# A change to a kernel

A Trainium2 kernel in Tile. Each change is traced through the code before it is run; then its result is given, and at the end why.

## The inputs

From the reference program:

~~~python
D_MODEL = 2048
BATCH = 1
SEQ = 256
DEPTH = 1
CTX_LEN = 256
GRID_W = 64
N_MIXERS = 3
MIXER_NA = 0
MIXER_GMLP = 1
MIXER_CONV = 2
NA_HEADS = 16
HEAD_DIM = D_MODEL // NA_HEADS
WIN_H = 8
WIN_W = 16
QROWS = 2
GM_WIDTH = 2 * D_MODEL
GM_GROUPS = 16
GM_GROUP_DIM = GM_WIDTH // GM_GROUPS
GM_CHUNK = 128
FFN_DIM = 5504
N_MOD = 6
EPS = 1e-6
kernel_name = 'hybrid_na_gmlp_shortconv_dit_block'
_drawn_inputs = setup_inputs
def setup_inputs(seed: int = 0) -> dict:
    key = jax.random.key(seed)
    keys = iter(jax.random.split(key, 40))
    def nrm(shape, s):
        return jax.random.normal(next(keys), shape, jnp.float32) * s
    d = D_MODEL
    n_na = len(range(MIXER_NA, DEPTH, N_MIXERS))
    n_gm = len(range(MIXER_GMLP, DEPTH, N_MIXERS))
    n_sc = len(range(MIXER_CONV, DEPTH, N_MIXERS))
    return {
        'x': nrm((BATCH, SEQ, d), 1.0),
        'c': nrm((BATCH, d), 1.0),
        'ctx': nrm((BATCH, CTX_LEN, d), 1.0),
        'c_ctx': nrm((d,), 1.0),
        'norm_mix_g': 1.0 + nrm((DEPTH, d), 0.1),
        'norm_ffn_g': 1.0 + nrm((DEPTH, d), 0.1),
        'w_ada': nrm((DEPTH, d, N_MOD * d), 0.5 * d ** -0.5),
        'b_ada': nrm((DEPTH, N_MOD * d), 0.02),
        'na_w_qkv': nrm((n_na, d, 3 * d), d ** -0.5),
        'na_q_g': 1.0 + nrm((n_na, HEAD_DIM), 0.1),
        'na_k_g': 1.0 + nrm((n_na, HEAD_DIM), 0.1),
        'na_rpb': nrm((n_na, NA_HEADS, 2 * WIN_H - 1, 2 * WIN_W - 1), 0.2),
        'na_w_o': nrm((n_na, d, d), d ** -0.5),
        'gm_w_in': nrm((n_gm, d, 2 * GM_WIDTH), d ** -0.5),
        'gm_v_g': 1.0 + nrm((n_gm, GM_WIDTH), 0.1),
        'gm_w_s': nrm((n_gm, GM_GROUPS, GM_CHUNK, GM_CHUNK), GM_CHUNK ** -0.5),
        'gm_b_s': 1.0 + nrm((n_gm, GM_GROUPS, GM_CHUNK), 0.1),
        'gm_w_out': nrm((n_gm, GM_WIDTH, d), GM_WIDTH ** -0.5),
        'sc_w_in': nrm((n_sc, d, 3 * d), d ** -0.5),
        'sc_conv_w': nrm((n_sc, 3, d), 3 ** -0.5),
        'sc_w_out': nrm((n_sc, d, d), d ** -0.5),
        'ffn_w_up': nrm((DEPTH, d, 2 * FFN_DIM), d ** -0.5),
        'ffn_conv_w': nrm((DEPTH, 3, 2 * FFN_DIM), 3 ** -0.5),
        'ffn_conv_b': nrm((DEPTH, 2 * FFN_DIM), 0.02),
        'ffn_w_down': nrm((DEPTH, FFN_DIM, d), FFN_DIM ** -0.5),
    }
def setup_inputs(seed=0):
    import zlib
    import numpy as np
    out = dict(_drawn_inputs(seed))
    spreads = {}
    factors = {'norm_mix_g': 8.0,
     'b_ada': 3.006,
     'na_q_g': 8.0,
     'na_k_g': 8.0,
     'na_rpb': 8.0,
     'ffn_conv_b': 24.931,
     'norm_ffn_g': 4.387}
    for name, (base, spread) in spreads.items():
        noise = np.random.default_rng([zlib.crc32(name.encode()), seed]).standard_normal(out[name].shape)
        drawn = base * np.exp(spread * noise) if base else spread * noise
        out[name] = __import__('jax').numpy.asarray(drawn.astype(out[name].dtype))
    for name, factor in factors.items():
        out[name] = (out[name] * factor).astype(out[name].dtype)
    return out
~~~

## The kernel

This version passes the check below. Lines that stand in the diff are not repeated here, as marked.

~~~python
# ... lines 1 to 3 stand in the diff
from concourse import mybir
from concourse._compat import with_exitstack
from concourse.masks import make_identity
F32 = mybir.dt.float32
F32R = mybir.dt.float32r
AF = mybir.ActivationFunctionType
ALU = mybir.AluOpType
AX = mybir.AxisListType
P = 128
D = 2048
T = 256
KD = D // P
NH = 16
HD = 128
GRID = 64
WIN = 16
# ... lines 20 to 26 stand in the diff
S_CW = 162
S_CB = S_CW + 3 * 2 * KF
S_END = S_CB + 2 * KF
@with_exitstack
def block_kernel(
    ctx: ExitStack,
    tc: tile.TileContext,
    xT: bass.AP,
    ctxT: bass.AP,
    small: bass.AP,
    rpb: bass.AP,
    w_ada: bass.AP,
    w_qkv: bass.AP,
    w_o: bass.AP,
    w_up: bass.AP,
    w_down: bass.AP,
    out: bass.AP,
):
    nc = tc.nc
    cp = ctx.enter_context(tc.tile_pool(name="cp", bufs=1))
    wp = ctx.enter_context(tc.tile_pool(name="wp", bufs=1))
    big = ctx.enter_context(tc.tile_pool(name="big", bufs=1))
    ps = ctx.enter_context(tc.tile_pool(name="ps", bufs=1, space=bass.MemoryType.PSUM))
    dp = ctx.enter_context(tc.tile_pool(name="dp", bufs=1, space=bass.MemoryType.DRAM))
    def pj():
        return ps.tile([P, CH], F32, tag="pj", name="pj", bufs=6)
    def ms():
        return ps.tile([P, CH], F32, tag="ms", name="ms", bufs=2)
    sm = cp.tile([P, S_END], F32, name="sm")
    nc.sync.dma_start(sm, small)
    ident = cp.tile([P, P], F32, name="ident")
    make_identity(nc, ident)
    ones = cp.tile([P, P], F32, name="ones")
    nc.gpsimd.memset(ones, 1.0)
    mhalf = cp.tile([P, 4], F32, name="mhalf")
    nc.gpsimd.memset(mhalf, -0.5)
    sel = cp.tile([P, 2], F32, name="sel")
    nc.vector.tensor_copy(sel, ident[:, 0:2])
    for g in range(1, 4):
        nc.vector.tensor_add(sel, sel, ident[:, 32 * g : 32 * g + 2])
    maskt = cp.tile([P, GRID], F32, name="maskt")
    nc.gpsimd.memset(maskt, 0.0)
    for half in range(2):
        rows = slice(GRID * half, GRID * half + GRID)
        lo = maskt[rows, 0 : GRID - WIN]
        nc.gpsimd.affine_select(
            out=lo, in_=lo, pattern=[[1, GRID - WIN]], compare_op=ALU.is_ge, fill=NEG,
            base=WIN // 2, channel_multiplier=-1,
        )
        hi = maskt[rows, WIN:GRID]
        nc.gpsimd.affine_select(
# ... lines 78 to 87 stand in the diff
    kg = sm[:, S_KG : S_KG + 1]
    shT = cp.tile([P, KD, 2], F32, name="shT")
    gsT = cp.tile([P, KD, 2], F32, name="gsT")
    g1T = cp.tile([P, KD], F32, name="g1T")
    sh2T = cp.tile([P, KD], F32, name="sh2T")
    gs2T = cp.tile([P, KD], F32, name="gs2T")
# ... lines 94 to 115 stand in the diff
        r = pool.tile([P, 4], F32, tag=name + "r", name=name + "r", bufs=2)
        t = pool.tile([P, 4], F32, tag=name + "t", name=name + "t", bufs=2)
        nc.gpsimd.tensor_tensor(out=r[:, :n], in0=v, in1=mhalf[:, :n], op=ALU.pow)
        nc.vector.tensor_mul(t[:, :n], r[:, :n], r[:, :n])
        nc.vector.tensor_mul(t[:, :n], t[:, :n], v)
        nc.vector.tensor_scalar(
            out=t[:, :n], in0=t[:, :n], scalar1=-0.5, scalar2=1.5, op0=ALU.mult, op1=ALU.add
# ... lines 123 to 135 stand in the diff
        )
        r = rsqrt_newton(pool, v[:, :nb], nb, name)
# ... lines 138 to 333 stand in the diff
                nc.tensor.matmul(sp, qh[:, h4, tq], kl[:, h4, :], start=False, stop=False)
# ... lines 335 to 448 stand in the diff
        )
        nc.vector.scalar_tensor_tensor(
            out=y[:, 1:], in0=z[:, : T - 1], scalar=sm[:, cw : cw + 1], in1=y[:, 1:],
            op0=ALU.mult, op1=ALU.add,
        )
        nc.vector.scalar_tensor_tensor(
            out=y[:, : T - 1], in0=z[:, 1:], scalar=sm[:, cw + 2 : cw + 3], in1=y[:, : T - 1],
# ... lines 456 to 491 stand in the diff
    import concourse.tile as _tile
    from concourse import mybir as _mybir
    from concourse.bass_utils import run_bass_kernel_spmd as _run
    a = {k: _np.asarray(v) for k, v in inputs.items()}
    def cols(v):
        return _np.asarray(v).reshape(-1, P).T
    c2 = _np.stack([cols(a["c"][0]), cols(a["c_ctx"])], axis=2).reshape(P, 2 * KD)
    cw = _np.stack([cols(a["ffn_conv_w"][0, i]) for i in range(3)], axis=2).reshape(P, -1)
    small = _np.concatenate(
        [
            c2, cols(a["norm_mix_g"][0]), cols(a["norm_ffn_g"][0]), cols(a["b_ada"][0]),
            cols(a["na_q_g"][0]), cols(a["na_k_g"][0]), cw, cols(a["ffn_conv_b"][0]),
        ],
        axis=1,
# ... lines 506 to 512 stand in the diff
    nc = _bacc.Bacc("TRN2", target_bir_lowering=False, num_devices=1)
    args = [
        nc.dram_tensor(k, v.shape, _mybir.dt.from_np(v.dtype), kind="ExternalInput").ap()
# ... lines 516 to 522 stand in the diff
~~~

## The check

Each version is built for the chip and then run in the instruction-level simulator with its race detector on. The run must end, and the outputs must be finite and agree with the reference within bounds. A version can fail by a data race, a semaphore race, a deadlock, NaN or inf, wrong values, a read of memory that it has not written, or a refusal by the build. The simulator fills memory that was never written with NaN and refuses most reads of bytes that still belong to an earlier tile. Tile gives a tile its slot at its first write; tiles of one tag take their slots in the order in which the code first writes them, while other ready work may be reordered; a deadlock over slots is found when the kernel is built. The race detector takes semaphore waits and drains, with what follows from them, as order. Queue order serves between TensorE's matmuls and transposes, except in the row-tile case below; on another engine it does not order a compute instruction's write after an earlier compute instruction's read, whatever the distance. It also counts as data races, when nothing orders them, two engines on one PSUM bank and 32-partition quadrant, reads included; two matmuls from different row tiles of one tiling mode into one bank and quadrant; and two Pool instructions in which different Q7 cores both read or both write the same 16 partitions, the cores being counted from each operand's start partition. A wait on an engine's compute instruction covers its earlier compute instructions. Most reads of SBUF or PSUM bytes last written under another tensor's name are refused, padding included.

## Change 1, to the kernel above

~~~diff
--- before.py
+++ after.py
@@ -1,3 +1,4 @@
+from collections import deque
 from contextlib import ExitStack
 import concourse.bass as bass
 import concourse.tile as tile
@@ -20,7 +21,8 @@
 FF = 5504
 KF = FF // P
 CH = 512
-KT = 4
+KT = 2
+WA = 3
 EPS = 1e-6
 NEG = -1e30
 S_C, S_GM, S_GF, S_B, S_QG, S_KG = 0, 32, 48, 64, 160, 161
@@ -78,10 +80,9 @@
             out=hi, in_=hi, pattern=[[-1, GRID - WIN]], compare_op=ALU.is_ge, fill=NEG,
             base=WIN // 2 - 1 - WIN, channel_multiplier=1,
         )
-    s32 = cp.tile([P, KD, 32], F32, name="s32")
-    nc.vector.memset(s32, 0.0)
+    sT = cp.tile([P, KD, 2], F32, name="sT")
     nc.scalar.activation(
-        s32[:, :, 0:2], sm[:, S_C : S_C + 32].rearrange("p (k two) -> p k two", two=2), AF.Silu
+        sT, sm[:, S_C : S_C + 32].rearrange("p (k two) -> p k two", two=2), AF.Silu
     )
     qg = cp.tile([P, 1], F32, name="qg")
     nc.vector.tensor_scalar_mul(qg, sm[:, S_QG : S_QG + 1], HD ** -0.5)
@@ -94,22 +95,25 @@
     g2T = cp.tile([P, KD], F32, name="g2T")
     NDR, REP = 7, 66
     rp = cp.tile([NH * NDR, 31], F32, name="rp")
-    for h in range(NH):
-        nc.sync.dma_start(rp[NDR * h : NDR * h + NDR, :], rpb[h, 4 : 4 + NDR, :])
-    def wload(src, k0, kn, c0, cn):
-        w = wp.tile([P, KT, CH], F32, tag="wr", name="wr", bufs=4)
-        nc.sync.dma_start(
+    nc.scalar.dma_start(rp, rpb)
+    def wload(src, k0, kn, c0, cn, pool=None):
+        if pool:
+            w, eng = pool.tile([P, KT, CH], F32, tag="wa", name="wa", bufs=WA), nc.sync
+        else:
+            w, eng = wp.tile([P, KT, CH], F32, tag="wr", name="wr", bufs=5), nc.sync
+        eng.dma_start(
             w[:, :kn, :cn],
             src[k0 * P : (k0 + kn) * P, c0 : c0 + cn].rearrange("(k p) f -> p k f", p=P),
         )
         return w
-    def wsplit(w, k0, kn, cn):
-        hi = wp.tile([P, 2, CH], F32R, tag="wh", name="wh", bufs=2)
-        lo = wp.tile([P, 2, CH], F32R, tag="wl", name="wl", bufs=2)
-        nc.scalar.copy(hi[:, :kn, :cn], w[:, k0 : k0 + kn, :cn])
+    def wpair(src, k0, kn, c0, cn):
+        w = wload(src, k0, kn, c0, cn)
+        hi = wp.tile([P, KT, CH], F32R, tag="wh", name="wh", bufs=2)
+        lo = wp.tile([P, KT, CH], F32R, tag="wl", name="wl", bufs=2)
+        nc.scalar.copy(hi[:, :kn, :cn], w[:, :kn, :cn])
         nc.vector.tensor_tensor(
-            out=lo[:, :kn, :cn], in0=w[:, k0 : k0 + kn, :cn],
-            in1=hi[:, :kn, :cn].bitcast(F32), op=ALU.subtract,
+            out=lo[:, :kn, :cn], in0=w[:, :kn, :cn], in1=hi[:, :kn, :cn].bitcast(F32),
+            op=ALU.subtract,
         )
         return hi, lo
     def rsqrt_newton(pool, v, n, name):
@@ -123,13 +127,7 @@
         )
         nc.vector.tensor_mul(r[:, :n], r[:, :n], t[:, :n])
         return r[:, :n]
-    def rstd_rows(pool, acc, nb, name):
-        sp = ms()
-        for b in range(nb):
-            nc.tensor.matmul(
-                sp[:, b : b + 1], acc[:, b * P : (b + 1) * P], ones[:, 0:1], start=(b == 0),
-                stop=(b == nb - 1), skip_group_check=True,
-            )
+    def rstd_rows(pool, sp, nb, name):
         v = pool.tile([P, 4], F32, tag=name + "v", name=name + "v")
         nc.vector.tensor_scalar(
             out=v[:, :nb], in0=sp[:, :nb], scalar1=1.0 / D, scalar2=EPS, op0=ALU.mult, op1=ALU.add
@@ -138,196 +136,294 @@
         dg = pool.tile([P, 4, P], F32, tag=name + "d", name=name + "d")
         for b in range(nb):
             nc.vector.tensor_scalar_mul(dg[:, b, :], ident, r[:, b : b + 1])
-        bp = ms()
+        bp = pj()
         nc.tensor.matmul(
             bp[:, : nb * P], ones, dg[:, :nb, :].rearrange("p b t -> p (b t)"), start=True, stop=True
         )
         rb = pool.tile([P, nb * P], F32, tag=name + "b", name=name + "b")
         nc.vector.tensor_copy(rb, bp[:, : nb * P])
         return rb
-    def ada_cols(pool, i, c, dst, bias_only, gcol=None):
-        acc = pool.tile([P, CH], F32, tag="acc", name="acc", bufs=2)
-        for q in range(KD // KT):
-            w = wload(w_ada, q * KT, KT, i * D + c * CH, CH)
-            for k in range(KT):
-                kt = q * KT + k
-                s = s32[:, kt, 0:1]
-                if kt == 0:
-                    nc.vector.tensor_scalar_mul(acc, w[:, k, :], s)
-                else:
-                    nc.vector.scalar_tensor_tensor(
-                        out=acc, in0=w[:, k, :], scalar=s, in1=acc, op0=ALU.mult, op1=ALU.add
-                    )
-        sp = ms()
-        for b in range(4):
-            nc.tensor.matmul(
-                sp[:, b : b + 1], acc[:, b * P : (b + 1) * P], ones[:, 0:1], start=(b == 0),
-                stop=(b == 3), skip_group_check=True,
-            )
-        d = dst[:, 4 * c : 4 * c + 4]
-        nc.vector.tensor_add(d, sp[:, 0:4], sm[:, S_B + i * KD + 4 * c : S_B + i * KD + 4 * c + 4])
-        if not bias_only:
-            nc.vector.scalar_tensor_tensor(
-                out=d, in0=d, scalar=1.0, in1=sm[:, gcol + 4 * c : gcol + 4 * c + 4],
-                op0=ALU.add, op1=ALU.mult,
-            )
-    oT = big.tile([P, NH, T], F32, tag="row", name="oT")
-    hctx = ExitStack()
-    hp = hctx.enter_context(tc.tile_pool(name="hp", bufs=1))
-    hh = hp.tile([P, KD, 2 * T], F32R, name="hh")
-    hl = hp.tile([P, KD, 2 * T], F32R, name="hl")
-    xctx = ExitStack()
-    xp = xctx.enter_context(tc.tile_pool(name="xp", bufs=1))
-    xa = xp.tile([P, KD, 2 * T], F32, name="xa")
-    nc.sync.dma_start(xa[:, :, 0:T], xT.rearrange("(k p) t -> p k t", p=P))
-    nc.sync.dma_start(xa[:, :, T : 2 * T], ctxT.rearrange("(k p) t -> p k t", p=P))
-    rpx = xp.tile([NH * NDR, REP, 31], F32, name="rpx")
-    nc.gpsimd.tensor_copy(rpx, rp.unsqueeze(1).to_broadcast([NH * NDR, REP, 31]))
-    rpd = dp.tile([NH * NDR, REP * 31], F32, name="rpd")
-    nc.scalar.dma_start(rpd, rpx.rearrange("p a b -> p (a b)"))
-    sacc = xp.tile([P, 2 * T], F32, name="sacc")
-    for kt in range(KD):
-        if kt == 0:
-            nc.scalar.activation(sacc, xa[:, kt, :], AF.Square)
-        else:
-            sq = xp.tile([P, 2 * T], F32, tag="sq", name="sq", bufs=2)
-            nc.scalar.activation(sq, xa[:, kt, :], AF.Square)
-            nc.vector.tensor_add(sacc, sacc, sq)
-    rb = rstd_rows(xp, sacc, 4, "x")
-    for kt in range(KD):
-        nc.vector.tensor_mul(xa[:, kt, :], xa[:, kt, :], rb)
-    kps = [pj() for _ in range(4)]
-    qps = [pj() for _ in range(2)]
-    def nat_quarter(psl, q, c0):
-        w = wload(w_qkv, q * KT, KT, c0, CH)
-        for half in range(2):
-            wh, wl = wsplit(w, half * 2, 2, CH)
-            for tt, pt in enumerate(psl):
-                ts = slice(tt * P, (tt + 1) * P)
-                for k in range(2):
-                    kt = q * KT + half * 2 + k
-                    first, last = kt == 0, kt == KD - 1
-                    nc.tensor.matmul(pt, hh[:, kt, ts], wh[:, k, :], start=first, stop=False)
-                    nc.tensor.matmul(pt, hh[:, kt, ts], wl[:, k, :], start=False, stop=False)
-                    nc.tensor.matmul(pt, hl[:, kt, ts], wh[:, k, :], start=False, stop=last)
-    for j in range(KD // KT):
-        blk = slice(4 * j, 4 * j + 4)
-        for which in range(2):
-            ap_ = ms()
-            for q in range(KD // KT):
-                w = wload(w_ada, q * KT, KT, which * D + j * CH, CH)
+    class Pieces(deque):
+        credit = 0.0
+        def tick(self, rate):
+            self.credit += rate
+            while self.credit >= 1.0:
+                self.credit -= 1.0
+                if self:
+                    self.popleft()()
+        def drain(self):
+            while self:
+                self.popleft()()
+    def ahead(pieces, n):
+        pieces = list(pieces)
+        def piece(i):
+            if i == 0:
+                for load, _ in pieces[:n]:
+                    load()
+            if i + n < len(pieces):
+                pieces[i + n][0]()
+            pieces[i][1]()
+        return [lambda i=i: piece(i) for i in range(len(pieces))]
+    ada, side = Pieces(), Pieces()
+    def ada_tasks(pool, i, c, dst, gcol=None):
+        st = {}
+        def load(q):
+            st[q] = wload(w_ada, q * KT, KT, i * D + c * CH, CH, pool)
+        def part(q):
+            def run():
+                if q == 0:
+                    st["acc"] = pool.tile([P, CH], F32, tag="acc", name="acc", bufs=1)
+                acc = st["acc"]
+                w = st[q]
                 for k in range(KT):
-                    nc.tensor.matmul(
-                        ap_[32 * k : 32 * k + 32, :], s32[:, q * KT + k, :], w[:, k, :],
-                        start=(q == 0), stop=(q == KD // KT - 1), tile_position=(0, 32 * k),
-                    )
-            ev = xp.tile([P, CH], F32, tag="ev", name="ev", bufs=2)
-            nc.scalar.copy(ev, ap_)
+                    s = sT[:, q * KT + k, 0:1]
+                    first = q == 0 and k == 0
+                    dst = acc if first else w[:, k, :]
+                    if k == 0:
+                        nc.vector.tensor_scalar_mul(dst, w[:, k, :], s)
+                    else:
+                        nc.scalar.mul(dst, w[:, k, :], s)
+                    if not first:
+                        nc.gpsimd.tensor_add(acc, acc, w[:, k, :])
+                if q == KD // KT - 1:
+                    finish()
+            return run
+        def finish():
             sp = ms()
             for b in range(4):
                 nc.tensor.matmul(
-                    sp[:, 2 * b : 2 * b + 2], ev[:, b * P : (b + 1) * P], sel, start=(b == 0),
-                    stop=(b == 3), skip_group_check=True,
-                )
-            dst = (shT, gsT)[which][:, blk, :]
-            bcol = S_B + which * KD + 4 * j
+                    sp[:, b : b + 1], st["acc"][:, b * P : (b + 1) * P], ones[:, 0:1],
+                    start=(b == 0), stop=(b == 3), skip_group_check=True,
+                )
+            d = dst[:, 4 * c : 4 * c + 4]
+            bc = S_B + i * KD + 4 * c
+            nc.vector.tensor_add(d, sp[:, 0:4], sm[:, bc : bc + 4])
+            if gcol is not None:
+                nc.vector.scalar_tensor_tensor(
+                    out=d, in0=d, scalar=1.0, in1=sm[:, gcol + 4 * c : gcol + 4 * c + 4],
+                    op0=ALU.add, op1=ALU.mult,
+                )
+        return [(lambda q=q: load(q), part(q)) for q in range(KD // KT)]
+    hp = ctx.enter_context(tc.tile_pool(name="hp", bufs=1))
+    hh = hp.tile([P, KD, 2 * T], F32R, tag="hh", name="hh")
+    hls = [hp.tile([P, KD // 2, 2 * T], F32R, tag=f"hl{i}", name=f"hl{i}") for i in range(2)]
+    def hl(kt, t):
+        return hls[kt // (KD // 2)][:, kt % (KD // 2), t]
+    kctx = ExitStack()
+    kv = kctx.enter_context(tc.tile_pool(name="kv", bufs=1))
+    xctx = ExitStack()
+    xp = xctx.enter_context(tc.tile_pool(name="xp", bufs=1))
+    s32 = xp.tile([P, KD, 32], F32, name="s32")
+    nc.vector.memset(s32, 0.0)
+    nc.scalar.copy(s32[:, :, 0:2], sT)
+    xx = big.tile([P, KD, 2 * T], F32, tag="row", name="xx")
+    xl, xc = xx[:, :, :T], xx[:, :, T:]
+    for part in range(4):
+        ks = slice(part * KD // 4, (part + 1) * KD // 4)
+        nc.sync.dma_start(xl[:, ks, :], xT.rearrange("(k p) t -> p k t", p=P)[:, ks, :])
+        nc.sync.dma_start(xc[:, ks, :], ctxT.rearrange("(k p) t -> p k t", p=P)[:, ks, :])
+    rpx = xp.tile([P, 4 * CH], F32, tag="wx", name="rpx", bufs=3)
+    rpv = rpx[: NH * NDR, : REP * 31]
+    nc.gpsimd.tensor_copy(
+        rpv.rearrange("p (a b) -> p a b", b=31), rp.unsqueeze(1).to_broadcast([NH * NDR, REP, 31])
+    )
+    rpd = dp.tile([NH * NDR, REP * 31], F32, name="rpd")
+    nc.scalar.dma_start(rpd, rpv)
+    sacc = None
+    for kt in range(KD):
+        sq = xp.tile([P, 2 * T], F32, tag="sq", name="sq", bufs=2)
+        nc.scalar.activation(sq, xx[:, kt, :], AF.Square)
+        if sacc is None:
+            sacc = sq
+        else:
+            nacc = xp.tile([P, 2 * T], F32, tag="sacc", name="sacc", bufs=2)
+            nc.vector.tensor_add(nacc, sacc, sq)
+            sacc = nacc
+    sums = pj()
+    for b in range(4):
+        nc.tensor.matmul(
+            sums[:, b : b + 1], sacc[:, b * P : (b + 1) * P], ones[:, 0:1],
+            start=(b == 0), stop=(b == 3), skip_group_check=True,
+        )
+    rb = rstd_rows(xp, sums, 4, "x")
+    def nat(psl, tt0, w, kt0, first, last):
+        wh, wl = w
+        for i, pt in enumerate(psl):
+            ts = slice((tt0 + i) * P, (tt0 + i + 1) * P)
+            for k in range(2):
+                kt = kt0 + k
+                a, z = first and k == 0, last and k == 1
+                nc.tensor.matmul(pt, hh[:, kt, ts], wh[:, k, :], start=a, stop=False)
+                nc.tensor.matmul(pt, hh[:, kt, ts], wl[:, k, :], start=False, stop=False)
+                nc.tensor.matmul(pt, hl(kt, ts), wh[:, k, :], start=False, stop=z)
+            side.tick(0.75)
+    def project(c0, nt):
+        psl = [pj() for _ in range(nt)]
+        for kt in range(0, KD, KT):
+            nat(psl, 0, wpair(w_qkv, kt, KT, c0, CH), kt, kt == 0, kt == KD - KT)
+            ada.tick(0.425 * nt)
+        return psl
+    kps = [pj() for _ in range(4)]
+    GR = 256
+    NB = GR // P
+    def ada_step(j, work=()):
+        ap_ = ms()
+        for q in range(4):
+            if q < len(work):
+                work[q]()
+            w = xp.tile([P, 4, 2, GR], F32, tag="wx", name="wx", bufs=3)
+            for which in range(2):
+                c0 = which * D + j * GR
+                nc.sync.dma_start(
+                    w[:, :, which, :],
+                    w_ada[q * CH : (q + 1) * CH, c0 : c0 + GR].rearrange("(k p) f -> p k f", p=P),
+                )
+            for k in range(4):
+                nc.tensor.matmul(
+                    ap_[32 * k : 32 * k + 32, :], s32[:, 4 * q + k, :],
+                    w[:, k, :, :].rearrange("p a b -> p (a b)"),
+                    start=(q == 0), stop=(q == 3), tile_position=(0, 32 * k),
+                )
+        for piece in work[4:]:
+            piece()
+        ev = xp.tile([P, CH], F32, tag="ev", name="ev")
+        nc.scalar.copy(ev, ap_)
+        sp = ms()
+        for b in range(2 * NB):
+            nc.tensor.matmul(
+                sp[:, 2 * b : 2 * b + 2], ev[:, b * P : (b + 1) * P], sel, start=(b == 0),
+                stop=(b == 2 * NB - 1), skip_group_check=True,
+            )
+        blk = slice(NB * j, NB * j + NB)
+        for which, dst in ((0, shT), (1, gsT)):
+            bcol = S_B + which * KD + NB * j
             nc.vector.tensor_tensor(
-                out=dst, in0=sp[:, 0:8].rearrange("p (b two) -> p b two", two=2),
-                in1=sm[:, bcol : bcol + 4].unsqueeze(2).to_broadcast([P, 4, 2]), op=ALU.add,
+                out=dst[:, blk, :],
+                in0=sp[:, 2 * NB * which : 2 * NB * (which + 1)].rearrange("p (b two) -> p b two", two=2),
+                in1=sm[:, bcol : bcol + NB].unsqueeze(2).to_broadcast([P, NB, 2]), op=ALU.add,
             )
-            if which == 1:
+        nc.vector.scalar_tensor_tensor(
+            out=gsT[:, blk, :], in0=gsT[:, blk, :], scalar=1.0,
+            in1=sm[:, S_GM + NB * j : S_GM + NB * j + NB].unsqueeze(2).to_broadcast([P, NB, 2]),
+            op0=ALU.add, op1=ALU.mult,
+        )
+        for kt in range(NB * j, NB * j + NB):
+            for st, x_ in ((0, xl), (1, xc)):
+                t = slice(st * T, (st + 1) * T)
                 nc.vector.scalar_tensor_tensor(
-                    out=dst, in0=dst, scalar=1.0,
-                    in1=sm[:, S_GM + 4 * j : S_GM + 4 * j + 4].unsqueeze(2).to_broadcast([P, 4, 2]),
-                    op0=ALU.add, op1=ALU.mult,
-                )
-        for kt in range(4 * j, 4 * j + 4):
-            for st in range(2):
-                t = slice(st * T, (st + 1) * T)
-                nc.scalar.activation(
-                    xa[:, kt, t], xa[:, kt, t], AF.Identity,
-                    bias=shT[:, kt, st : st + 1], scale=gsT[:, kt, st : st + 1],
-                )
-            nc.vector.tensor_copy(hh[:, kt, :], xa[:, kt, :])
-            nc.vector.tensor_tensor(
-                out=hl[:, kt, :], in0=xa[:, kt, :], in1=hh[:, kt, :].bitcast(F32), op=ALU.subtract
-            )
-        nat_quarter(kps, j, D)
-        nat_quarter(qps, j, 0)
+                    out=x_[:, kt, :], in0=x_[:, kt, :], scalar=gsT[:, kt, st : st + 1], in1=rb[:, t],
+                    op0=ALU.mult, op1=ALU.mult,
+                )
+                sh = shT[:, kt, st : st + 1]
+                nc.scalar.activation(hh[:, kt, t], x_[:, kt, :], AF.Identity, bias=sh)
+                nc.vector.scalar_tensor_tensor(
+                    out=hl(kt, t), in0=x_[:, kt, :], scalar=sh, in1=hh[:, kt, t].bitcast(F32),
+                    op0=ALU.add, op1=ALU.subtract,
+                )
+    vsum = kv.tile([P, 4, CH], F32, tag="kh", name="vsum")
+    qsum = kv.tile([P, 4, CH], F32, tag="kl", name="qsum")
+    def first_products(j):
+        kt0 = NB * j
+        st = {}
+        def k_pair(h0):
+            if h0 == 0:
+                st["k"] = wpair(w_qkv, kt0, NB, D, CH)
+            nat(kps[h0 : h0 + 2], h0, st["k"], kt0, j == 0, kt0 == KD - NB)
+        def acc_pair(c0, acc, h0):
+            if h0 == 0:
+                st[c0] = wpair(w_qkv, kt0, NB, c0, CH)
+            pr_ = [pj() for _ in range(2)]
+            nat(pr_, h0, st[c0], kt0, True, True)
+            for i in range(2):
+                if j == 0:
+                    nc.scalar.copy(acc[:, h0 + i, :], pr_[i])
+                else:
+                    nc.vector.tensor_add(acc[:, h0 + i, :], acc[:, h0 + i, :], pr_[i])
+        return [
+            lambda: k_pair(0), lambda: k_pair(2), lambda: acc_pair(2 * D, vsum, 0),
+            lambda: acc_pair(2 * D, vsum, 2), lambda: acc_pair(0, qsum, 0),
+        ]
+    ada_step(0)
+    for j in range(KD // NB):
+        work = first_products(j)
+        if j + 1 < KD // NB:
+            ada_step(j + 1, work)
+        else:
+            for piece in work:
+                piece()
     xctx.close()
+    om = big.tile([P, NH, 2 * T], F32R, tag="row", name="om")
     actx = ExitStack()
     ap = actx.enter_context(tc.tile_pool(name="ap", bufs=1))
+    def row2k(name):
+        return ap.tile([P, CH], F32, tag="r2", name=name, bufs=3)
     def norm_transpose(pt, gcol, dh, dl, t0):
-        sq = ap.tile([P, CH], F32, tag="sq", name="sq")
-        nc.scalar.activation(sq, pt, AF.Square)
         ss = ap.tile([P, 4], F32, tag="ss", name="ss", bufs=2)
-        nc.vector.tensor_reduce(
-            out=ss, in_=sq.rearrange("p (h d) -> p h d", d=HD), axis=AX.X, op=ALU.add
-        )
+        qn = row2k("qn")
+        for h in range(4):
+            hc = slice(h * HD, (h + 1) * HD)
+            nc.scalar.activation(qn[:, hc], pt[:, hc], AF.Square, accum_out=ss[:, h : h + 1])
         nc.vector.tensor_scalar(
             out=ss, in0=ss, scalar1=1.0 / HD, scalar2=EPS, op0=ALU.mult, op1=ALU.add
         )
         r = rsqrt_newton(ap, ss, 4, "n")
-        qn = ap.tile([P, 4, HD], F32, tag="qn", name="qn", bufs=2)
         nc.vector.tensor_tensor(
-            out=qn, in0=pt.rearrange("p (h d) -> p h d", d=HD),
+            out=qn.rearrange("p (h d) -> p h d", d=HD), in0=pt.rearrange("p (h d) -> p h d", d=HD),
             in1=r.unsqueeze(2).to_broadcast([P, 4, HD]), op=ALU.mult,
         )
         tp = ms()
         for h in range(4):
-            nc.tensor.transpose(tp[:, h * P : (h + 1) * P], qn[:, h, :], ident)
+            nc.tensor.transpose(tp[:, h * P : (h + 1) * P], qn[:, h * HD : (h + 1) * HD], ident)
         tpv = tp.rearrange("p (h t) -> p h t", t=P)
         nc.scalar.activation(dh[:, :, t0 : t0 + P], tpv, AF.Copy, scale=gcol)
         nc.vector.scalar_tensor_tensor(
             out=dl[:, :, t0 : t0 + P], in0=tpv, scalar=gcol,
             in1=dh[:, :, t0 : t0 + P].bitcast(F32), op0=ALU.mult, op1=ALU.subtract,
         )
-    for g in range(4):
-        if g:
-            kps = [pj() for _ in range(4)]
-            for q in range(KD // KT):
-                nat_quarter(kps, q, D + g * CH)
-        kh = ap.tile([P, 4, 2 * T], F32R, tag="kh", name="kh")
-        kl = ap.tile([P, 4, 2 * T], F32R, tag="kl", name="kl")
+    def split_k(kps):
+        kh = kv.tile([P, 4, 2 * T], F32R, tag="kh", name="kh")
+        kl = kv.tile([P, 4, 2 * T], F32R, tag="kl", name="kl")
         for tt in range(4):
             norm_transpose(kps[tt], kg, kh, kl, tt * P)
-        if g:
-            qps = [pj() for _ in range(2)]
-            for q in range(KD // KT):
-                nat_quarter(qps, q, g * CH)
+        return kh, kl
+    def split_q(qps):
         qh = ap.tile([P, 4, T], F32R, tag="qh", name="qh")
         ql = ap.tile([P, 4, T], F32R, tag="ql", name="ql")
         for tt in range(2):
             norm_transpose(qps[tt], qg, qh, ql, tt * P)
+        return qh, ql
+    def split_v(vps):
         vh = ap.tile([P, 4, CH], F32R, tag="vh", name="vh")
         vl = ap.tile([P, 4, CH], F32R, tag="vl", name="vl")
-        def project_v():
-            vps = [pj() for _ in range(4)]
-            for q in range(KD // KT):
-                nat_quarter(vps, q, 2 * D + g * CH)
-            for tt in range(4):
-                nc.scalar.copy(vh[:, tt, :], vps[tt])
-                nc.vector.tensor_tensor(
-                    out=vl[:, tt, :], in0=vps[tt], in1=vh[:, tt, :].bitcast(F32), op=ALU.subtract
-                )
-        for h4 in range(4):
+        for tt in range(4):
+            nc.scalar.copy(vh[:, tt, :], vps[tt])
+            nc.vector.tensor_tensor(
+                out=vl[:, tt, :], in0=vps[tt], in1=vh[:, tt, :].bitcast(F32), op=ALU.subtract
+            )
+        return vh, vl
+    def attention(g, q, k, v):
+        (qh, ql), (kh, kl), (vh, vl) = q, k, v
+        def head(h4):
             h = 4 * g + h4
-            bt = ap.tile([P, 6, GRID], F32, tag="bt", name="bt", bufs=2)
-            for half in range(2):
-                nc.sync.dma_start(
-                    bt[GRID * half : GRID * half + GRID],
-                    bass.AP(
-                        rpd.tensor,
-                        rpd.offset + (h * NDR + 1 - half) * REP * 31 + 15,
-                        [[30, GRID], [REP * 31, 6], [1, GRID]],
-                    ),
-                )
-            nc.gpsimd.tensor_tensor(
-                out=bt, in0=bt, in1=maskt.unsqueeze(1).to_broadcast([P, 6, GRID]), op=ALU.add
-            )
-            pth = ap.tile([P, 4, T], F32R, tag="pth", name="pth")
-            ptl = ap.tile([P, 4, T], F32R, tag="ptl", name="ptl")
-            for qt in range(2):
+            st = {}
+            def scores(qt):
+                if qt == 0:
+                    st["bt"] = ap.tile([P, 6, GRID], F32, tag="bt", name="bt", bufs=2)
+                    for half in range(2):
+                        nc.gpsimd.dma_start(
+                            st["bt"][GRID * half : GRID * half + GRID],
+                            bass.AP(
+                                rpd.tensor,
+                                rpd.offset + (h * NDR + 1 - half) * REP * 31 + 15,
+                                [[30, GRID], [REP * 31, 6], [1, GRID]],
+                            ),
+                        )
+                    nc.gpsimd.tensor_tensor(
+                        out=st["bt"], in0=st["bt"],
+                        in1=maskt.unsqueeze(1).to_broadcast([P, 6, GRID]), op=ALU.add,
+                    )
+                    st["ph"] = ap.tile([P, 4, T], F32R, tag="pth", name="pth")
+                    st["pl"] = ap.tile([P, 4, T], F32R, tag="ptl", name="ptl")
                 tq = slice(qt * P, (qt + 1) * P)
                 sp = ms()
                 nc.tensor.matmul(sp, qh[:, h4, tq], kh[:, h4, :], start=True, stop=False)
@@ -335,114 +431,155 @@
                 nc.tensor.matmul(sp, ql[:, h4, tq], kh[:, h4, :], start=False, stop=True)
                 s0 = 2 - 2 * qt
                 nc.vector.tensor_add(
-                    sp[:, :T], sp[:, :T], bt[:, s0 : s0 + 4, :].rearrange("p a b -> p (a b)")
+                    sp[:, :T], sp[:, :T],
+                    st["bt"][:, s0 : s0 + 4, :].rearrange("p a b -> p (a b)"),
                 )
                 nm = ap.tile([P, 1], F32, tag="nm", name="nm", bufs=2)
                 nc.vector.tensor_reduce(out=nm, in_=sp, axis=AX.X, op=ALU.max, negate=True)
-                pr = ap.tile([P, 2 * T], F32, tag="pr", name="pr", bufs=2)
+                pr = row2k("pr")
                 rs = ap.tile([P, 1], F32, tag="rs", name="rs", bufs=2)
                 nc.scalar.activation(pr, sp, AF.Exp, bias=nm, accum_out=rs)
                 nc.vector.reciprocal(rs, rs)
-                nc.vector.tensor_scalar_mul(pr, pr, rs)
-                tp = ms()
+                nc.scalar.mul(pr, pr, rs)
+                st[qt] = pr
+            def turn(qt):
+                tq = slice(qt * P, (qt + 1) * P)
+                pr, tp = st[qt], ms()
                 for kt in range(4):
                     nc.tensor.transpose(
                         tp[:, kt * P : (kt + 1) * P], pr[:, kt * P : (kt + 1) * P], ident
                     )
                 tpv = tp.rearrange("p (k q) -> p k q", q=P)
-                nc.scalar.copy(pth[:, :, tq], tpv)
+                nc.scalar.copy(st["ph"][:, :, tq], tpv)
                 nc.vector.tensor_tensor(
-                    out=ptl[:, :, tq], in0=tpv, in1=pth[:, :, tq].bitcast(F32), op=ALU.subtract
-                )
-            if h4 == 0:
-                project_v()
-            op = ms()
-            hc = slice(h4 * HD, (h4 + 1) * HD)
-            for kt in range(4):
-                nc.tensor.matmul(op[:, :T], vh[:, kt, hc], pth[:, kt, :], start=(kt == 0), stop=False)
-                nc.tensor.matmul(op[:, :T], vh[:, kt, hc], ptl[:, kt, :], start=False, stop=False)
-                nc.tensor.matmul(op[:, :T], vl[:, kt, hc], pth[:, kt, :], start=False, stop=(kt == 3))
-            nc.scalar.copy(oT[:, h, :], op[:, :T])
-        for c in range(4):
-            if g < 3:
-                (
-                    lambda: ada_cols(ap, 2, c, g1T, True),
-                    lambda: ada_cols(ap, 3, c, sh2T, True),
-                    lambda: ada_cols(ap, 4, c, gs2T, False, S_GF),
-                )[g]()
-    actx.close()
-    hctx.close()
-    def proj(src, kn, c0, cn, mov):
+                    out=st["pl"][:, :, tq], in0=tpv, in1=st["ph"][:, :, tq].bitcast(F32),
+                    op=ALU.subtract,
+                )
+            def weigh():
+                ph, pl, op = st["ph"], st["pl"], ms()
+                hc = slice(h4 * HD, (h4 + 1) * HD)
+                for kt in range(4):
+                    nc.tensor.matmul(
+                        op[:, :T], vh[:, kt, hc], ph[:, kt, :], start=(kt == 0), stop=False
+                    )
+                    nc.tensor.matmul(op[:, :T], vh[:, kt, hc], pl[:, kt, :], start=False, stop=False)
+                    nc.tensor.matmul(
+                        op[:, :T], vl[:, kt, hc], ph[:, kt, :], start=False, stop=(kt == 3)
+                    )
+                nc.scalar.copy(om[:, h, :T], op[:, :T])
+                nc.vector.tensor_tensor(
+                    out=om[:, h, T:], in0=op[:, :T], in1=om[:, h, :T].bitcast(F32), op=ALU.subtract
+                )
+            return scores, turn, weigh
+        out = []
+        heads = [head(h4) for h4 in range(4)]
+        for h4, (scores, turn, weigh) in enumerate(heads):
+            out += [lambda f=scores: f(0), lambda f=scores: f(1)]
+            if h4:
+                out.append(heads[h4 - 1][2])
+            out += [lambda f=turn: f(0), lambda f=turn: f(1)]
+        out.append(heads[3][2])
+        return out
+    cols = [ada_tasks(ap, 2, c, g1T) for c in range(4)]
+    cols += [ada_tasks(ap, 3, c, sh2T) for c in range(4)]
+    cols += [ada_tasks(ap, 4, c, gs2T, S_GF) for c in range(4)]
+    ada.extend(ahead(sum(cols, []), WA - 1))
+    v = split_v([vsum[:, tt, :] for tt in range(4)])
+    q = split_q([qsum[:, tt, :] for tt in range(2)])
+    k = split_k(kps)
+    for g in range(4):
+        side.extend(attention(g, q, k, v))
+        if g < 3:
+            kps = project(D + (g + 1) * CH, 4)
+            side.drain()
+            k = split_k(kps)
+            q = split_q(project((g + 1) * CH, 2))
+            v = split_v(project(2 * D + (g + 1) * CH, 4))
+    ada.drain()
+    def proj(src, kn, c0, cn, mov, tick, k_lo=0, k_hi=None, pts=None):
         nb = cn // P
-        pts = [pj() for _ in range(nb)]
-        for k0 in range(0, kn, KT):
-            w = wload(src, k0, min(KT, kn - k0), c0, cn)
-            for s0 in range(k0, min(k0 + KT, kn), 2):
-                n = min(2, kn - s0)
-                wh, wl = wsplit(w, s0 - k0, n, cn)
-                for b in range(nb):
-                    bs = slice(b * P, (b + 1) * P)
-                    for k in range(n):
-                        kt = s0 + k
-                        nc.tensor.matmul(
-                            pts[b], wh[:, k, bs], mov[:, kt, :], start=(kt == 0), stop=False
-                        )
-                        nc.tensor.matmul(
-                            pts[b][:, :T], wl[:, k, bs], mov[:, kt, :T], start=False,
-                            stop=(kt == kn - 1),
-                        )
+        pts = pts or [pj() for _ in range(nb)]
+        for k0 in range(k_lo, k_hi or kn, KT):
+            n = min(KT, kn - k0)
+            wh, wl = wpair(src, k0, n, c0, cn)
+            for b in range(nb):
+                bs = slice(b * P, (b + 1) * P)
+                for k in range(n):
+                    kt = k0 + k
+                    nc.tensor.matmul(
+                        pts[b], wh[:, k, bs], mov(kt, slice(0, 2 * T)), start=(kt == 0), stop=False
+                    )
+                    nc.tensor.matmul(
+                        pts[b][:, :T], wl[:, k, bs], mov(kt, slice(0, T)), start=False,
+                        stop=(kt == kn - 1),
+                    )
+            tick()
         return pts
-    octx = ExitStack()
-    ow = octx.enter_context(tc.tile_pool(name="ow", bufs=1))
-    om = ow.tile([P, NH, 2 * T], F32R, name="om")
-    xr = ow.tile([P, KD, T], F32, name="xr")
-    nc.sync.dma_start(xr, xT.rearrange("(k p) t -> p k t", p=P))
-    for h in range(NH):
-        nc.scalar.copy(om[:, h, :T], oT[:, h, :])
-        nc.vector.tensor_tensor(
-            out=om[:, h, T:], in0=oT[:, h, :], in1=om[:, h, :T].bitcast(F32), op=ALU.subtract
-        )
-    x1 = big.tile([P, KD, T], F32, tag="row", name="x1")
-    sacc2 = ow.tile([P, T], F32, name="sacc2")
+    x1 = hp.tile([P, KD, T], F32, tag="hl0", name="x1")
+    nc.sync.dma_start(x1, xT.rearrange("(k p) t -> p k t", p=P))
+    sacc2 = ap.tile([P, CH], F32, tag="acc", name="sacc2")[:, :T]
+    omv = lambda kt, c: om[:, kt, c]
     for c in range(4):
-        pts = proj(w_o, NH, c * CH, CH, om)
+        pts = None
+        if c == 0:
+            pts = proj(w_o, NH, 0, CH, omv, lambda: side.tick(2.5), 0, 12)
+            side.drain()
+        pts = proj(w_o, NH, c * CH, CH, omv, lambda: None, 0 if c else 12, NH, pts)
         for b in range(4):
             db = 4 * c + b
-            t = ow.tile([P, T], F32, tag="t", name="t", bufs=2)
-            u = ow.tile([P, T], F32, tag="u", name="u", bufs=2)
+            tu = row2k("tu")
+            t, u = tu[:, :T], tu[:, T:]
             nc.scalar.copy(t, pts[b][:, T:])
             nc.vector.tensor_add(u, pts[b][:, :T], t)
             nc.vector.scalar_tensor_tensor(
-                out=x1[:, db, :], in0=u, scalar=g1T[:, db : db + 1], in1=xr[:, db, :],
+                out=x1[:, db, :], in0=u, scalar=g1T[:, db : db + 1], in1=x1[:, db, :],
                 op0=ALU.mult, op1=ALU.add,
             )
             if db == 0:
                 nc.scalar.activation(sacc2, x1[:, db, :], AF.Square)
             else:
-                sq2 = ow.tile([P, T], F32, tag="sq2", name="sq2", bufs=2)
-                nc.scalar.activation(sq2, x1[:, db, :], AF.Square)
-                nc.vector.tensor_add(sacc2, sacc2, sq2)
-    rb2 = rstd_rows(cp, sacc2, 2, "y")
-    octx.close()
+                nc.scalar.activation(t, x1[:, db, :], AF.Square)
+                nc.vector.tensor_add(sacc2, sacc2, t)
+    sums2 = ms()
+    for b in range(2):
+        nc.tensor.matmul(
+            sums2[:, b : b + 1], sacc2[:, b * P : (b + 1) * P], ones[:, 0:1], start=(b == 0),
+            stop=(b == 1), skip_group_check=True,
+        )
+    actx.close()
+    kctx.close()
     fp = ctx.enter_context(tc.tile_pool(name="fp", bufs=1))
-    hf = fp.tile([P, KD, 2 * T], F32R, name="hf")
-    act = fp.tile([P, KF, 2 * T], F32R, name="act")
+    rb2 = rstd_rows(fp, sums2, 2, "y")
+    hf = hp.tile([P, KD, 2 * T], F32R, tag="hh", name="hf")
+    act0 = big.tile([P, KD, 2 * T], F32R, tag="row", name="act0")
+    act1 = hp.tile([P, KD // 2, 2 * T], F32R, tag="hl1", name="act1")
+    act2 = fp.tile([P, KF - 24, 2 * T], F32R, name="act2")
+    def act(f, c):
+        if f < 16:
+            return act0[:, f, c]
+        if f < 24:
+            return act1[:, f - 16, c]
+        return act2[:, f - 24, c]
     for kt in range(KD):
         t = fp.tile([P, T], F32, tag="t", name="t", bufs=2)
-        nc.vector.tensor_mul(t, x1[:, kt, :], rb2)
-        nc.scalar.activation(
-            t, t, AF.Identity, bias=sh2T[:, kt : kt + 1], scale=gs2T[:, kt : kt + 1]
-        )
-        nc.scalar.copy(hf[:, kt, :T], t)
-        nc.vector.tensor_tensor(
-            out=hf[:, kt, T:], in0=t, in1=hf[:, kt, :T].bitcast(F32), op=ALU.subtract
-        )
-    def conv(pt, f):
+        nc.vector.scalar_tensor_tensor(
+            out=t, in0=x1[:, kt, :], scalar=gs2T[:, kt : kt + 1], in1=rb2,
+            op0=ALU.mult, op1=ALU.mult,
+        )
+        sh = sh2T[:, kt : kt + 1]
+        nc.scalar.activation(hf[:, kt, :T], t, AF.Identity, bias=sh)
+        nc.vector.scalar_tensor_tensor(
+            out=hf[:, kt, T:], in0=t, scalar=sh, in1=hf[:, kt, :T].bitcast(F32),
+            op0=ALU.add, op1=ALU.subtract,
+        )
+    def drop(pt):
         t = fp.tile([P, T], F32, tag="t", name="t", bufs=2)
-        z = fp.tile([P, T], F32, tag="z", name="z", bufs=2)
-        y = fp.tile([P, T], F32, tag="y", name="y", bufs=2)
+        z = fp.tile([P, T], F32, tag="z", name="z", bufs=4)
         nc.scalar.copy(t, pt[:, T:])
         nc.vector.tensor_add(z, pt[:, :T], t)
+        return z
+    def conv(z, f):
+        y = fp.tile([P, T], F32, tag="y", name="y", bufs=3)
         cw = S_CW + 3 * f
         nc.scalar.activation(
             y, z, AF.Identity, bias=sm[:, S_CB + f : S_CB + f + 1], scale=sm[:, cw + 1 : cw + 2]
@@ -456,36 +593,64 @@
             op0=ALU.mult, op1=ALU.add,
         )
         return y
-    for ci, c0 in enumerate(range(0, FF, CH)):
+    gates = {}
+    def gate(y, f):
+        gates[f] = fp.tile([P, T], F32, tag="gt", name="gt", bufs=5)
+        nc.scalar.activation(gates[f], y, AF.Silu)
+    def up(y, f):
+        nc.vector.tensor_mul(y, y, gates[f])
+        nc.scalar.copy(act(f, slice(0, T)), y)
+        nc.vector.tensor_tensor(
+            out=act(f, slice(T, 2 * T)), in0=y, in1=act(f, slice(0, T)).bitcast(F32),
+            op=ALU.subtract,
+        )
+    def feature(pt, f, fn, fc):
+        st = {}
+        def a():
+            st["z"] = drop(pt)
+        def b():
+            st["y"] = conv(st["z"], fc)
+        def c():
+            fn(st["y"], f)
+        return a, b, c
+    banks = []
+    def bank():
+        banks.append(0)
+        return ms() if (len(banks) - 1) % 8 >= 6 else pj()
+    def tick():
+        side.tick(1.6)
+        ada.tick(0.25)
+    ada.extend(ahead(sum([ada_tasks(fp, 5, c, g2T) for c in range(4)], []), WA - 1))
+    hfv = lambda kt, c: hf[:, kt, c]
+    for c0 in range(0, FF, CH):
         cn = min(CH, FF - c0)
-        gates = []
-        for b, pt in enumerate(proj(w_up, KD, c0, cn, hf)):
-            y = conv(pt, c0 // P + b)
-            gt = fp.tile([P, T], F32, tag="gt", name="gt", bufs=4)
-            nc.scalar.activation(gt, y, AF.Silu)
-            gates.append(gt)
-        for b, pt in enumerate(proj(w_up, KD, FF + c0, cn, hf)):
-            f = c0 // P + b
-            y = conv(pt, KF + f)
-            nc.vector.tensor_mul(y, y, gates[b])
-            nc.scalar.copy(act[:, f, :T], y)
-            nc.vector.tensor_tensor(
-                out=act[:, f, T:], in0=y, in1=act[:, f, :T].bitcast(F32), op=ALU.subtract
-            )
-        if 1 <= ci < 5:
-            ada_cols(fp, 5, ci - 1, g2T, True)
+        for c1, fn, o in ((c0, gate, 0), (FF + c0, up, KF)):
+            pts = proj(w_up, KD, c1, cn, hfv, tick, pts=[bank() for _ in range(4)][: cn // P])
+            side.drain()
+            parts = []
+            for b, pt in enumerate(pts):
+                f = c0 // P + b
+                parts.append(feature(pt, f, fn, o + f))
+            for i in range(len(parts) + 2):
+                for j, step in ((i, 0), (i - 1, 1), (i - 2, 2)):
+                    if 0 <= j < len(parts):
+                        side.append(parts[j][step])
+    ada.drain()
+    def finish(db, pt):
+        z = drop(pt)
+        nc.vector.scalar_tensor_tensor(
+            out=x1[:, db, :], in0=z, scalar=g2T[:, db : db + 1], in1=x1[:, db, :],
+            op0=ALU.mult, op1=ALU.add,
+        )
+        nc.sync.dma_start(out[db * P : (db + 1) * P, :], x1[:, db, :])
     for c in range(4):
-        for b, pt in enumerate(proj(w_down, KF, c * CH, CH, act)):
-            db = 4 * c + b
-            t = fp.tile([P, T], F32, tag="t", name="t", bufs=2)
-            z = fp.tile([P, T], F32, tag="z", name="z", bufs=2)
-            nc.scalar.copy(t, pt[:, T:])
-            nc.vector.tensor_add(z, pt[:, :T], t)
-            nc.vector.scalar_tensor_tensor(
-                out=x1[:, db, :], in0=z, scalar=g2T[:, db : db + 1], in1=x1[:, db, :],
-                op0=ALU.mult, op1=ALU.add,
-            )
-            nc.sync.dma_start(out[db * P : (db + 1) * P, :], x1[:, db, :])
+        pts = proj(
+            w_down, KF, c * CH, CH, act, lambda: side.tick(0.8), pts=[bank() for _ in range(4)]
+        )
+        side.drain()
+        for b, pt in enumerate(pts):
+            side.append(lambda db=4 * c + b, pt=pt: finish(db, pt))
+    side.drain()
 def kernel(**inputs):
     import numpy as _np
     import concourse.bacc as _bacc
@@ -506,7 +671,7 @@
     )
     arrays = {
         "in_xT": a["x"][0].T, "in_ctxT": a["ctx"][0].T, "in_small": small,
-        "in_rpb": a["na_rpb"][0], "in_w_ada": a["w_ada"][0], "in_w_qkv": a["na_w_qkv"][0],
+        "in_rpb": a["na_rpb"][0][:, 4:11].reshape(-1, 31), "in_w_ada": a["w_ada"][0], "in_w_qkv": a["na_w_qkv"][0],
         "in_w_o": a["na_w_o"][0], "in_w_up": a["ffn_w_up"][0], "in_w_down": a["ffn_w_down"][0],
     }
     arrays = {k: _np.ascontiguousarray(v) for k, v in arrays.items()}
@@ -516,7 +681,7 @@
         for k, v in arrays.items()
     ]
     args.append(nc.dram_tensor("out_dram", (D, T), _mybir.dt.float32, kind="ExternalOutput").ap())
-    with _tile.TileContext(nc) as tc:
+    with _tile.TileContext(nc, schedule_with_timeline_sim=True) as tc:
         block_kernel(tc, *args)
     r = _run(nc, [arrays], core_ids=[0])
     return _np.ascontiguousarray(r.results[0]["out_dram"].T)[None]
~~~

### Trace

1. The hunks in order.
 - Constants: `KT = 2`, `WA = 3`.
 - `sT` replaces `s32` in `cp`; `s32` moves to `xp`.
 - `rp` is loaded by one scalar-queue DMA from a host array of 112 rows; the host slice changes to match.
 - `wload`, `wpair`: tags wr (5), wa (3), wh and wl (2).
 - `rstd_rows` takes finished sums; its broadcast bank is `pj`.
 - `Pieces`, `ahead`, `ada_tasks`: deferred work with tag acc.
 - Pools are now hp (hh, hl0, hl1), kv (kh, kl), xp, ap and fp; `xx`, `om`, `act0` share row.
 - `ada_step` and `first_products` form the first phase; attention is cut into pieces.
 - `proj` takes ranges, banks and a tick; x1, hf and act1 reuse hl0, hh and hl1.
 - The FFN uses `bank()`, six pj then two ms; the scheduler option is set.

2. Does SBUF hold, in bytes per partition, tiles rounded to 32?
 - cp: sm 2048 (506 floats), ident and ones 1024, mhalf and sel 64, maskt 256, sT 128, qg 32, shT and gsT 256, four of 64 = 256, rp 128: 4192.
 - wp: 5·4096 + 4·4096 = 36864. big: 32768. hp: 32768 + 2·16384 = 65536. kv: 16384. Base 155744.
 - xp: s32 2048, wx 24576, sq and sacc 8192, xv/xr/xt 160, xd and xb 4096, ev 2048 = 41120; total 196864.
 - ap: r2 6144, ss 64, nr and nt 128, qh/ql 8192, vh/vl 16384, bt 3072, pth/ptl 8192, nm and rs 128, wa 12288, acc 2048 = 56640; total 212384.
 - fp without kv: 139360 + small 160, yd 2048, yb 1024, act2 19·2048 = 38912, t/z/y/gt 14336, wa 12288, acc 2048 = 210176.
 The Trainium skill gives 224 − 16 KiB, about 208 KiB. The ap phase fits by about 450 bytes: tight, but inside.

3. Host rpb: `[:, 4:11].reshape(-1, 31)` is 16·7 = 112 rows, equal to `rp`. `rpv` is 112 by 66·31 = 2046 and all written. The bias read reaches 15 + 30·63 + 63 = 1968 in its row, below 2046.

4. First modulation. For j = 0, q = 0..3, `w` holds rows q·512.., and `s32[:, 4 * q + k, :]` matches row block 4q+k. The four outputs lie in separate column tiles of one bank with full-height rows, each with its own quadrant, so `start=(q == 0)` clears only its own. `sel` picks rows 0/32/64/96 and 1/33/65/97. Columns b = 0,1 give shift and b = 2,3 scale; `2 * NB * which` picks 0..3 or 4..7. At j = 7, blk is 14..15. `rpx` shares tag wx at 8192 bytes and is written first.

5. Normalised x: `x_ * gsT * rb`, then hh = x + sh, and hl = (x + sh) − hh with the same `sh`. That agrees with the old product followed by an affine.

6. PSUM in the first phase. Sums and bp are freed before the loop finishes with them; kps hold 4 pj, and `pr_` takes 2 at a time: 6. `ap_` and `sp` use ms, two slots. K accumulates with start at j = 0, k = 0 and stop at kt = 15. V and Q close a group per j and are summed in vsum, qsum: copy at j = 0, add later. Only qsum 0..1 is written, and only `range(2)` is read.

7. vsum occupies tag kh with one slot. Is it overwritten early? `split_v` and `split_q` stand before `split_k(kps)`, so the readers precede the new kh and kl.

8. Attention pieces: 20 per group; K projection gives 8·4·0.75 = 24 ticks, then `side.drain()`, before kh is rewritten. The tile() for pth of head h stands before weigh(h−1), but its first write is in turn, after `out.append(heads[h4 - 1][2])`. One slot suffices. r2 holds at most two live pr of three. Every ms tile is consumed inside its piece. Group 3 runs under w_o's kt 0..11, which read heads 0..11 only; drain precedes kt 12.

9. Deferred modulation: piece i loads i+2 and consumes i, so three wa slots are enough. acc is rewritten only after the matmul of `finish`. `dst` is rebound only inside `run`; `finish` sees the outer one. All Pool adds start at partition 0. `nc.scalar.mul` gets a [P,1] operand, and the skill lets ACTIVATE take scale per partition. 12·8 = 96 pieces against 102 credits, then `ada.drain()` before g1T is read.

10. FFN banks: proj m even takes 4 pj, odd takes 2 pj and 2 ms. With the previous group pending that is 6 pj and 2 ms. Does the deferred `finish`, which takes `sp = ms()`, collide? Credit is near 0 or near 1 after 102.0, so two pieces run per proj; finish pieces 7, 15, 23, 31 fall in m = 3, 7, 11, 15, all odd. Both ms slots then belong to that proj's own pts[2], pts[3], whose `drop` stands later in the code.

11. Is that a deadlock? sp waits for a drop. The drops need their own matmuls, t and z; none needs sp, acc or g2T, which is read only in the last `finish(db, pt)`. m's matmuls need wr, wh, wl and pj, and the two ms slots that they already hold. The next ms first write, in m+2, comes after sp in tag order, and the drops of m do not depend on it. So there is no cycle: the unready sp matmul is passed by ready work, and slots are granted at first write. It costs delay; it would hang only if emission were strictly in code order.

12. FFN slots: z live 2 of 4, y 2 of 3, gt 4 of 5. Last chunk 384 gives 3 tiles; the fourth bank object is never written, so it takes no slot. The last up group's 9 pieces finish by tick 12 of w_down (k0 = 22), before kt 40 is read at k0 = 40. k0 = 42 has n = 1, with all slices `:kn`.

13. Reuse: x1 in hl0 is 16·256·4 = 16384, and hf in hh is 32768. The last readers are in the g = 2 projections, earlier in code. om's last read, in w_o, precedes the first write of act0. sacc2 takes tag acc after `ada.drain()`; its first write is at db = 0. Pools close xp, then ap, then kv: last in, first out.

14. Nothing found fails for certain. The riskiest new access is the ms tile of `finish` under odd FFN projections, closed by `drop` not depending on it; next are the roughly 450 bytes in ap. The forecast is a pass, with deadlock as the likeliest alternative.

Verdict before the run: it passes the check (chance of passing: 80 in 100).

### Result

The version passed the check.

## Why change 1 passed

A near version deadlocked:

~~~text
DeadlockException: Deadlock detected!
Tile ms_7173 (needed by I-7174, InstMatmult from kernel.py::194) is waiting for a slot of tag 'ms' (without tag= or offset=, a tile's tag is its name) of pool 'ps' (bufs=2); all of that tag's slots are held by ms_7019, ms_7020.
If the tiles on a line above must be live at the same time, raise bufs= for their tag or give some of them another tag.
  line 683, in kernel: with _tile.TileContext(nc, linearize=True) as tc:
~~~

From that version to this one (the hunks that bear on the fault; 6 others are left out):

~~~diff
--- before.py
+++ after.py
@@ -681,5 +682,5 @@
     ]
     args.append(nc.dram_tensor("out_dram", (D, T), _mybir.dt.float32, kind="ExternalOutput").ap())
-    with _tile.TileContext(nc, linearize=True) as tc:
+    with _tile.TileContext(nc, schedule_with_timeline_sim=True) as tc:
         block_kernel(tc, *args)
     r = _run(nc, [arrays], core_ids=[0])
~~~

The easiest place to break is the shared tag `ms` with `bufs=2`. In the FFN, `bank()` gives every second projection two `ms` tiles, `pts[2]` and `pts[3]`. They are written from its first matmuls and released only by `drop(pt)`, a piece queued on `side` after that projection returns. Inside the projection, `ada.tick(0.25)` pops the piece that runs `finish()`, whose `sp = ms()` needs a third slot. In code order `sp` comes before the drops.

What keeps it right is that `_tile.TileContext(nc, schedule_with_timeline_sim=True)` does not set `linearize=True`, so the rule stated under The check holds: other ready work may be reordered. `sp` waits for a slot, while the drops depend only on their own matmuls and on free `t` and `z` slots, so they run ahead and release `ms`. No drop needs `sp`, `acc` or `g2T`, and the next `ms` first write in the code comes after `sp`.

The near version had `linearize=True`. Its message shows a matmul waiting for an `ms` slot held by `ms_7019` and `ms_7020`. The consecutive names fit the list that creates `pts`. The waiter is a matmul at line 194, which by the hunk headers is the matmul in `finish()` in the version that passed, and no other matmul stands near that line. Kept in code order, the matmul blocks the drops that would free its slot. Changing the flag alone was not run.

On a chip. No chip run of this version is shown, and a pass in the simulator leaves that open.

The trace in hindsight. The forecast was right. Steps 10 and 11 decided it: they place the four `finish` pieces in odd projections, find both `ms` slots held there, and separate an in-order build, which hangs, from a reordering one, which does not. The near version's message bears out that condition. Recounted: 96 pieces against 102 credits; pieces 7, 15, 23, 31 in projections 3, 7, 11, 15; 212384 bytes, about 450 below the limit of about 212,800. Step 11 rested on the rule of reordering stated under The check, not on printed scheduler code; the pass settles that doubt, and the build also settles the narrow space sum of step 2. No second fault was named.

To carry over. When deferred pieces allocate from a PSUM tag whose slots the surrounding projection already holds, check whether the releasing reads stand later in the code. If they do, the build depends on the scheduler being allowed to move them ahead, so a switch to strict code order deadlocks.
